# A change to a kernel

A Trainium2 kernel in raw Bass. Each change is traced through the code before it is run; then its result is given, and at the end why.

## The inputs

From the reference program:

~~~python
D_MODEL = 1024
BATCH = 1
SEQ = 512
DEPTH = 1
D_SSM = 512
SSM_GROUP = 16
N_SSM_GROUPS = D_SSM // SSM_GROUP
SSM_STATE = 64
D_ATTN = 512
HEAD_DIM = 64
N_HEADS = D_ATTN // HEAD_DIM
D_MIX = D_SSM + D_ATTN
D_IN = D_SSM + 3 * D_ATTN
MOBA_BLOCK = 256
MOBA_TOPK = 3
Q_CHUNK = 32
N_BUCKETS = 32
MAX_DISTANCE = 128
N_MEM = 256
X_HEADS = 4
X_HEAD_DIM = 128
D_X = X_HEADS * X_HEAD_DIM
D_FF = 2816
CONV_W = 3
EPS = 1e-6
NEG = -1e30
kernel_name = 'hybrid_s5_moba_memxattn_convffn'
~~~

The reference program's inputs, by name, type and shape:

~~~text
x: float32 [1, 512, 1024]
mem: float32 [1, 256, 1024]
norm_mix: float32 [1, 1024]
w_in: float32 [1, 1024, 2048]
attn_qn: float32 [1, 64]
attn_kn: float32 [1, 64]
ssm_lam_re: float32 [1, 32, 64]
ssm_lam_im: float32 [1, 32, 64]
ssm_log_step: float32 [1, 32]
ssm_b_re: float32 [1, 32, 64, 16]
ssm_b_im: float32 [1, 32, 64, 16]
ssm_c_re: float32 [1, 32, 16, 64]
ssm_c_im: float32 [1, 32, 16, 64]
ssm_d: float32 [1, 512]
ssm_w_glu: float32 [1, 512, 512]
ssm_b_glu: float32 [1, 512]
gnorm_ssm: float32 [1, 512]
gnorm_attn: float32 [1, 512]
w_out: float32 [1, 1024, 1024]
rel_bias: float32 [32, 8]
norm_xattn: float32 [1, 1024]
norm_mem: float32 [1, 1024]
x_wq: float32 [1, 1024, 512]
x_wkv: float32 [1, 1024, 1024]
x_wo: float32 [1, 512, 1024]
x_qn: float32 [1, 128]
x_kn: float32 [1, 128]
norm_ffn: float32 [1, 1024]
ffn_w_up: float32 [1, 1024, 5632]
ffn_conv_w: float32 [1, 3, 1, 5632]
ffn_conv_b: float32 [1, 5632]
ffn_w_down: float32 [1, 2816, 1024]
~~~

## The kernel

This version passes the check below. Parts that the changes do not touch are left out, as marked.

~~~python
import math
from contextlib import ExitStack
import numpy as np
import concourse.bass as bass
from concourse import mybir
T = 512
TT = T // 128
D = 1024
KD = D // 128
DS = 512
G, CG, NS = 32, 16, 64
GP = G // 2
H, HD = 8, 64
M = 256
MT = M // 128
XH, XD = 4, 128
DF = 2816
FT = DF // 128
# ... lines 19 to 21 left out
L = 8
NC = T // L
# ... lines 24 to 33 stand in the diff
    COL[_n] = _at
    _at += _k
NG = _at
U_SSM, U_Q, U_K, U_V, U_MK, U_MV = 0, 4, 8, 12, 16, 20
U_GLU, U_OUT, U_XQ, U_XO, U_UP, U_DOWN = 24, 26, 34, 38, 42, 86
U_OA = U_OUT + 4
GLU_AT = [8, 10, 12, 14]
# ... lines 41 to 58 left out
    half = NB // 2
# ... lines 60 to 70 left out
def layer(nc, A, out):
# ... lines 72 to 79 left out
    with ctx:
        def sb(name, shape, dt=f32):
            return ctx.enter_context(nc.sbuf_tensor(name, shape, dt))
        def sem(name):
            return ctx.enter_context(nc.semaphore(name))
        wring = sb("wring", [128, 4, 2, 1024], f32r)
        xs = sb("xs", [128, 2, KD, T], f32r)
        bs = sb("bs", [128, 2, 2048], f32r)
# ... lines 88 to 99 stand in the diff
        lsum = sb("lsum", [128, 48])
# ... lines 101 to 106 left out
        def region(at, *dims):
            n = int(np.prod(dims))
            v = F[:, at:at + n]
            if len(dims) == 1:
                return v
            names = "abcd"[:len(dims)]
            return v.rearrange(f"p ({' '.join(names)}) -> p {' '.join(names)}",
                               **{k: d for k, d in zip(names, dims)})
# ... lines 115 to 117 left out
        R0 = 4096
        ca = region(R0, 2, 2, QP * (L + 1) * CG)
# ... lines 120 to 126 stand in the diff
        yb = region(R0 + 10112, 512)
        bmat = region(R0 + 10112, 2, GP, CG)
        yst = region(R0 + 10624, 512)
        cmat = region(R0 + 11136, 3, GP, CG)
# ... lines 131 to 139 left out
        R1 = R0 + 12416
# ... lines 141 to 150 stand in the diff
        xbc = qk[:, 2, :]
        x3row = region(R1 + 4096, 2, D)
        vrow = region(R1 + 4096, TT, 512)
        mrow = region(R1 + 4096, 2048)
        R2 = R1 + 6144
# ... lines 156 to 158 left out
        kT = region(R2 + 2048, 4, T)
# ... lines 160 to 172 stand in the diff
        su0_out, su_out, u0_in, u_in = sem("su0_out"), sem("su_out"), sem("u0_in"), sem("u_in")
# ... lines 174 to 177 left out
        out_done = sem("out_done")
# ... lines 179 to 185 stand in the diff
        bank_full = [sem(f"bank_full{i}") for i in range(8)]
        bank_free = [sem(f"bank_free{i}") for i in range(8)]
        act_hi = sem("act_hi")
# ... lines 189 to 193 left out
        sq_done = sem("sq_done")
        ms_ready = sem("ms_ready")
# ... lines 196 to 202 stand in the diff
        w1p_ready, ca_ready = sem("w1p_ready"), sem("ca_ready")
# ... lines 204 to 216 left out
        uses, fills = {}, [0] * 8
        def use(bank, name):
# ... lines 219 to 230 stand in the diff
                for i in range(4):
                    use(6 + i % 2, f"{pre}{i}")
            for p in "qkv":
                for t in range(TT):
                    use(t, f"{p}{t}")
# ... lines 236 to 243 stand in the diff
                if s >= H and s % H == 0:
# ... lines 245 to 274 left out
            for x in range(3):
# ... lines 276 to 282 stand in the diff
        DONE.update({U_UP + j: f"f{j}" for j in range(2 * FT)})
        def wait_unit(eng, u, r=0):
# ... lines 285 to 287 left out
            else:
                eng.wait_ge(unit_used, r * 4 + sum(v not in DONE for v in range(u + 1)))
        def fill(pe, name, r=0):
            bank, n = uses[name]
            if n > 0:
                pe.wait_ge(bank_free[bank], r + n)
            return pb[bank]
        def filled(ins, name):
            ins.then_inc(bank_full[uses[name][0]], 1)
        def read(eng, name, r=0):
            bank, n = uses[name]
            eng.wait_ge(bank_full[bank], r + (n + 1))
            return pb[bank]
        def drained(ins, name):
            ins.then_inc(bank_free[uses[name][0]], 1)
        def after_drain(eng, name, r=0):
            bank, n = uses[name]
            eng.wait_ge(bank_free[bank], r + (n + 1))
# ... lines 306 to 329 left out
        w_in = A["w_in"][0].rearrange("(k p) n -> p k n", p=128)
        w_kv = A["x_wkv"][0].rearrange("(k p) n -> p k n", p=128)
        w_glu = A["ssm_w_glu"][0].rearrange("(k p) n -> p k n", p=128)
        w_out = A["w_out"][0].rearrange("(k p) n -> p k n", p=128)
        w_xq = A["x_wq"][0].rearrange("(k p) n -> p k n", p=128)
        w_xo = A["x_wo"][0].rearrange("(k p) n -> p k n", p=128)
        w_up = A["ffn_w_up"][0].rearrange("(k p) n -> p k n", p=128)
# ... lines 337 to 344 stand in the diff
            if u < U_GLU:
# ... lines 346 to 357 left out
                return w_xo[:, :, 512 * p:512 * p + 512]
# ... lines 359 to 365 stand in the diff
            return 2, 512
        def raw_unit(u):
            r = raw[:, u // 2 % 2, :]
            a, b = unit_dims(u)
            if b in (128, 256) or U_OUT <= u < U_XQ:
                v = r.rearrange("p (k n) -> p k n", k=a)
                return v[:, :, (u % 2) * b:(u % 2) * b + b]
            return r[:, (u % 2) * 1024:(u % 2) * 1024 + 1024].rearrange("p (k n) -> p k n", k=a)
        def w_unit(u, part):
            a, b = unit_dims(u)
            return wring[:, u % 4, part, :].rearrange("p (k n) -> p k n", k=a)
        def load_chunk(eng, c, r=0):
            if c >= 2:
                eng.wait_ge(hi_done, r * 4 + 2 * (c - 1))
                eng.wait_ge(lo_done, r * 4 + 2 * (c - 1))
            src = chunk_src(c, r)
            eng.dma_start(raw[:, c % 2, :].rearrange("p (k n) -> p k n", k=src.shape[1]), src)\
               .then_inc(raw_in[c % 2], 16)
        def unit_gain(u):
            if U_OA <= u < U_XQ:
                return COL["gnorm_attn"] + 2 * ((u - U_OA) // 2)
            if U_XQ <= u < U_XO:
# ... lines 388 to 397 stand in the diff
            if g is None:
                ins = nc.scalar.activation(w_unit(u, 0), raw_unit(u), ACT.Copy)
            else:
                for k in range(2):
                    ins = nc.scalar.activation(w_unit(u, 0)[:, k, :], raw_unit(u)[:, k, :], ACT.Copy,
                                               scale=gcol[:, g + k:g + k + 1])
            ins.then_inc(hi_done, 1)
        def split_lo(dve, u, r=0):
            dve.wait_ge(hi_done, r * 4 + (u + 1))
            g = unit_gain(u)
            if g is None:
                ins = nc.vector.tensor_tensor(w_unit(u, 1), raw_unit(u), w_unit(u, 0).bitcast(f32), ALU.subtract)
            else:
                for k in range(2):
                    ins = nc.vector.scalar_tensor_tensor(
                        out=w_unit(u, 1)[:, k, :], in0=raw_unit(u)[:, k, :], scalar=gcol[:, g + k:g + k + 1],
                        in1=w_unit(u, 0)[:, k, :].bitcast(f32), op0=ALU.mult, op1=ALU.subtract)
            ins.then_inc(lo_done, 1)
        def mm3(ps, lh, ll, rh, rl_, first, last):
            nc.tensor.matmul(ps, lh, rh, start=first, stop=False)
            nc.tensor.matmul(ps, lh, rl_, start=False, stop=False)
            return nc.tensor.matmul(ps, ll, rh, start=False, stop=last)
# ... lines 420 to 451 left out
        def slot_used(eng, g, x):
            if g in (NP - 2, NP - 1):
                read(eng, f"e{x}1")
            elif g < NP:
# ... lines 456 to 461 stand in the diff
        EVN = {n: i for i, (n, _, _) in enumerate(EV)}
        EVC, at = {}, 0
# ... lines 464 to 478 left out
        def row_square(act, event, t, row):
            if n_sq[0] > 0:
                act.wait_ge(sq_done, n_sq[0])
            n_sq[0] += 1
            c = EVC[event] + t
            to = {"x": junk, "me": junk}.get(event[0:2], junk_late)
            nc.scalar.activation(to[:, 0:row.shape[1]], row, ACT.Square, accum_out=sq[:, c:c + 1])\
                .then_inc(sq_done, 1)
# ... lines 487 to 531 stand in the diff
                v = scr_u.rearrange("(g c) i k -> i c g k", c=CG)
                for d in range(L):
                    sync.dma_start(ub[d * CG:(d + 1) * CG, groups, :], v[L - 1 - d][:, groups, :]).then_inc(done, 16)
# ... lines 535 to 547 left out
            def y_back(q):
# ... lines 549 to 552 left out
                for g in range(QG):
# ... lines 554 to 564 stand in the diff
# ... lines 565 to 642 left out
        def _(pool):
# ... lines 644 to 669 left out
            def sub(o, a, b):
# ... lines 671 to 679 stand in the diff
# ... lines 680 to 687 left out
            ts(c(7), c(7), TOP, -TOP, ALU.min, ALU.max).then_inc(ang_ready, 1)
# ... lines 689 to 704 left out
# ... lines 705 to 711 stand in the diff
# ... lines 712 to 725 left out
            def w1p_table(q):
                g0 = q * QP
                shape = [128, QP, L, CG]
# ... lines 729 to 734 left out
# ... lines 735 to 742 stand in the diff
                t1, t2 = view(ptmp[:, 0, :], QP, L + 1, CG), view(ptmp[:, 1, :], QP, L + 1, CG)
# ... lines 744 to 752 left out
                nc.gpsimd.tensor_tensor(o[1], t1, t2, ALU.subtract).then_inc(ca_ready, 1)
                pool.wait_ge(ca_ready, q + 1)
# ... lines 755 to 762 stand in the diff
# ... lines 763 to 829 left out
        def _(act):
# ... lines 831 to 835 left out
            def A_(o, i, f, **k):
                return nc.scalar.activation(o, i, f, **k)
            def inv_root(name):
                act.wait_ge(ms_ready, EVN[name] + 1)
# ... lines 840 to 894 stand in the diff
            drained(A_(yst[0:H, 0:384], p[0:H, 0:384], ACT.Copy), "relb")
            def evac(name, dst, src=lambda p: p[:, :]):
                drained(A_(dst, src(read(act, name)), ACT.Copy), name)
# ... lines 898 to 910 left out
            def y_out(q):
                if q >= 1:
                    act.wait_ge(sy_out[q - 1], 16)
                for b, n in enumerate("eo"):
                    drained(A_(yb.rearrange("p (a b k) -> p a b k", b=2, k=NC)[:, :, b, :],
                               read(act, f"y{n}{q}")[:, 0:QP * NC].rearrange("p (a k) -> p a k", a=QP), ACT.Copy),
                            f"y{n}{q}")
            def rows(name, dst, tiles=range(TT)):
                for t in tiles:
# ... lines 920 to 922 left out
                    if name in head_sq:
# ... lines 924 to 934 stand in the diff
            def kt_evac(t):
                c = COL["attn_kn"]
                drained(A_(kT[:, :, t * 128:(t + 1) * 128], read(act, f"kt{t}")[:, :].rearrange("p (a b) -> p a b", a=4),
# ... lines 938 to 948 left out
            A_(ph[:, 0], turn_at[0], ACT.Sin, scale=-2 * math.pi, bias=quart[:, 0:1]).then_inc(ph_ready, 1)
            kernels_in(0)
# ... lines 951 to 957 stand in the diff
            split_hi(act, 11)
# ... lines 959 to 1176 left out
        def _(dve):
# ... lines 1178 to 1183 left out
            def tt(o, a, b, op):
                return V.tensor_tensor(o, a, b, op)
            def ts(o, a, s1, s2, o1, o2):
                return V.tensor_scalar(o, a, s1, s2, o1, o2)
            def stt(o, a, s1, b, o1, o2):
                return V.scalar_tensor_tensor(out=o, in0=a, scalar=s1, in1=b, op0=o1, op1=o2)
            def lo_of(src, hi, lo, g=1.0):
                n_hi[0] += 1
                dve.wait_ge(act_hi, n_hi[0])
                return stt(lo, src, g, hi.bitcast(f32), ALU.mult, ALU.subtract)
# ... lines 1194 to 1233 left out
            V.memset(ones[:, :], 1.0).then_inc(ones_ok, 1)
            V.memset(quart[:, :], math.pi / 2)
            dve.wait_ge(ones_ok, 1)
# ... lines 1237 to 1256 stand in the diff
                link(stt(c(20), c(20), MAGIC, c(19), ALU.subtract, ALU.subtract))
                link(V.tensor_scalar_add(c(21), c(20), 96.0))
                link(V.tensor_scalar_sub(c(21), c(21), 96.0))
                link(tt(c(22), c(20), c(21), ALU.subtract))
            shape = [128, GP, NC]
            steps = kidx[:, :].unsqueeze(1).to_broadcast(shape)
            ta, tb, tc = turn_at[0], turn_at[1], ph[:, 0]
            def turns(step):
# ... lines 1265 to 1270 left out
                if step == 2:
                    link(stt(tc, tc, MAGIC, ta, ALU.subtract, ALU.subtract))
                    link(tt(tb, tb, tc, ALU.subtract))
# ... lines 1274 to 1299 stand in the diff
                b = [pw[:, i, :, m:m + 1].to_broadcast([128, GP, m]) for i in range(2)]
# ... lines 1301 to 1307 left out
                if m < 4:
# ... lines 1309 to 1348 stand in the diff
                else:
# ... lines 1350 to 1378 left out
            def transposed(pre, dst, gain, scale, tiles=range(TT)):
                for t in tiles:
                    p = read(dve, f"{pre}{t}")
                    drained(ts(dst[:, :, t * 128:(t + 1) * 128], p[:, :].rearrange("p (a b) -> p a b", a=4),
# ... lines 1383 to 1388 left out
            head_rows("q", qk, range(TT), H, HD)
# ... lines 1390 to 1396 stand in the diff
            split_lo(dve, 13)
# ... lines 1398 to 1694 left out
        def _(pe):
            def mm(o, l, r, start=True, stop=True):
                return nc.tensor.matmul(o, l, r, start=start, stop=stop)
            def tr(o, i):
                return nc.tensor.transpose(o, i, ident[0:i.shape[0], 0:i.shape[0]])
            def used(ins, u):
                if u in DONE:
# ... lines 1702 to 1718 stand in the diff
                    pe.wait_ge(lo_done, u + 1)
# ... lines 1720 to 1731 left out
            def proj_tile(u, u0, pre, t):
                rows_tile(u, u0, 4, x_tile, t, TT, f"{pre}{t}")
            def proj(u, u0, pre):
                for t in range(TT):
                    proj_tile(u, u0, pre, t)
            def mk_tile(n):
                rows_tile(U_MK + n // MT, U_MK, 4, m_tile, n % MT, MT, f"mk{n % MT}")
# ... lines 1739 to 1821 stand in the diff
# ... lines 1822 to 1849 left out
            def outputs(q):
# ... lines 1851 to 1860 left out
                for a in range(QP):
                    at = (a * (L + 1) + 1) * CG
                    for part in range(2):
                        for c in range(2):
                            half = slice(c * 64, c * 64 + 64)
                            for b in range(2):
                                rows = slice(b * NS, (b + 1) * NS)
# ... lines 1868 to 1872 left out
            def head_transposes(pre, base, src, t):
                pe.wait_ge(xn_ready, base + t + 1)
                p = fill(pe, f"{pre}{t}")
# ... lines 1876 to 1882 stand in the diff
                proj_tile(6, U_Q, "q", t)
# ... lines 1884 to 1902 left out
            for t in range(TT):
                proj_tile(12, U_V, "v", t)
                if t == 0:
# ... lines 1906 to 1912 stand in the diff
# ... lines 1913 to 2181 left out
            def down_phase(pre, g0, products):
# ... lines 2183 to 2188 left out
                for x in range(products):
                    for t in range(2):
                        down_product(g0 + NP - 2, x, t, pb[E_BANK[x][t]], False, False)
# ... lines 2192 to 2208 stand in the diff
    aps["buckets"] = nc.dram_tensor("in_buckets", (NB + 1, 384), mybir.dt.float32, kind="ExternalInput").ap()
# ... lines 2210 to 2213 left out
~~~

## The check

Each version is built for the chip and then run in the instruction-level simulator with its race detector on. The run must end, and the outputs must be finite and agree with the reference within bounds. A version can fail by a data race, a semaphore race, a deadlock, NaN or inf, wrong values, a read of memory that it has not written, or a refusal by the build. The simulator fills memory that was never written with NaN and refuses most reads of bytes that still belong to an earlier tile.

## Change 1, to the kernel above

~~~diff
--- before.py
+++ after.py
@@ -24,10 +24,10 @@
 QG = 8
 NQ = G // QG
 QP = QG // 2
+PIECES = [(0, 1), (1, 1), (2, 2), (4, 2), (6, 2)]
 GAINS = [("norm_xattn", 8), ("norm_mem", 8), ("norm_ffn", 8), ("gnorm_ssm", 4),
          ("gnorm_attn", 4), ("ssm_d", 4), ("ssm_b_glu", 4), ("x_qn", 1), ("x_kn", 1),
          ("attn_qn", 1), ("attn_kn", 1)]
-N_GAIN = len(GAINS) + 2
 COL = {}
 _at = 0
 for _n, _k in GAINS:
@@ -88,12 +88,11 @@
         raw = sb("raw", [128, 2, 2048])
         ident = sb("ident", [128, 128])
         ones = sb("ones", [128, 1])
-        lsrow = sb("lsrow", [GP, 2])
         relb = sb("relb", [NB + 1, H])
-        gcol = sb("gcol", [128, NG])
-        ccol = sb("ccol", [128, 4, 2 * FT])
-        lam = sb("lam", [128, 3 * GP])
-        nmix = sb("nmix", [128, KD])
+        cols = sb("cols", [128, NG + 8 * FT])
+        gcol, ccol_flat = cols[:, 0:NG], cols[:, NG:NG + 8 * FT]
+        first = sb("first", [128, KD + 3 * GP])
+        nmix, lam = first[:, 0:KD], first[:, KD:KD + 3 * GP]
         sp = sb("sp", [128, 24, GP])
         pw = sb("pw", [128, 2, GP, L + 1])
         nmx = sb("nmx", [128, 64])
@@ -120,7 +119,6 @@
         kt = region(R0 + 3328, QG, 128)
         toep = region(R0 + 4352, QG, 128)
         ub = region(R0 + 5376, G, NC)
-        craw = region(R0 + 5376, 2, 4, 128)
         zb = region(R0 + 7424, 2, QP, NC)
         dtmp = region(R0 + 7936, 4, QP, NC)
         ptmp = region(R0 + 8960, 2, 576)
@@ -141,10 +139,7 @@
         uT = region(R1, NQ, T)
         xv = region(R1, MT, 512)
         yT = region(R0 + 5376, NQ, T)
-        grow = region(R0 + 7936, 128)[0:NG]
-        nrow = region(R0 + 8832, 128)[0:KD]
-        crow = region(R0 + 8064, 2, 128)[0:88]
-        prow = region(R0 + 8320, 3, 128)[0:GP]
+        xt = region(0, KD, T)
         qk = region(R1 + 2048, TT, 512)
         sg = region(R1 + 2048, 4, 512)
         gffn = region(0, D)
@@ -160,13 +155,14 @@
         head_sq = {"q": pbuf, "k": kT}
         xr = region(R2, TT, D)
         cv = region(R2, 4, T)
-        memr = mrow.rearrange("p (t d) -> p t d", t=MT)
-        ccol_flat = ccol[:, :, :].rearrange("p a b -> p (a b)")
+        memT = mrow.rearrange("p (k t) -> p k t", k=KD)
+        memr = region(R2 + 2048, MT, D)
         pb = [ctx.enter_context(nc.psum_tensor(f"pb{i}", [128, 512], f32)) for i in range(8)]
         raw_in = [sem("raw_in0"), sem("raw_in1")]
-        first_in = sem("first_in")
+        piece_in = [sem(f"piece_in{i}") for i in range(len(PIECES))]
+        k0_hi, u_hi, u_lo, u_ready = sem("k0_hi"), sem("u_hi"), sem("u_lo"), sem("u_ready")
         x_in = [sem(f"x_in{t}") for t in range(TT)]
-        mem_in, conv_in = sem("mem_in"), sem("conv_in")
+        mem_in, memt_in = sem("mem_in"), sem("memt_in")
         par_in, gain_in = sem("par_in"), sem("gain_in")
         c_in, b_in, relb_in = sem("c_in"), sem("b_in"), sem("relb_in")
         tab_out, scr_out, bias_in = sem("tab_out"), sem("scr_out"), sem("bias_in")
@@ -179,7 +175,7 @@
         ident_ok, zero_ok, ones_ok = sem("ident_ok"), sem("zero_ok"), sem("ones_ok")
         half_ok, far_zero = sem("half_ok"), sem("far_zero")
         gq_ready = sem("gq_ready")
-        step_row, relb_ok = sem("step_row"), sem("relb_ok")
+        relb_ok = sem("relb_ok")
         dve_step, act_step, pool_step = sem("dve_step"), sem("act_step"), sem("pool_step")
         hi_done, lo_done = sem("hi_done"), sem("lo_done")
         unit_used = sem("unit_used")
@@ -196,7 +192,7 @@
         rs_ready, pow_ready = sem("rs_ready"), sem("pow_ready")
         xn_ready = sem("xn_ready")
         xr_ready, x2r_ready = sem("xr_ready"), sem("x2r_ready")
-        nrow_in, lre_ready = sem("nrow_in"), sem("lre_ready")
+        lre_ready, cneg_ready = sem("lre_ready"), sem("cneg_ready")
         stp_ready, sa_ready, mag_ready = sem("stp_ready"), sem("sa_ready"), sem("mag_ready")
         ang_ready, sin_ready = sem("ang_ready"), sem("sin_ready")
         den_ready, turn_ready, ph_ready = sem("den_ready"), sem("turn_ready"), sem("ph_ready")
@@ -219,12 +215,7 @@
             uses[name] = (bank, fills[bank])
             fills[bank] += 1
         def plan():
-            use(4, "nmix"); use(5, "lam")
-            for b in range(4):
-                use(b, f"xa{b}")
-            for b in range(4):
-                use(4 + b, f"xc{b}")
-            use(6, "cr"); use(7, "cm"); use(4, "xb"); use(5, "par"); use(6, "relb")
+            use(4, "xb"); use(6, "relb")
             for m in range(4):
                 use(m, f"u{m}")
             def four(pre):
@@ -236,8 +227,8 @@
             for q in range(NQ):
                 use(4, f"w1r{q}"); use(5, f"w1i{q}"); use(6, f"ka{q}"); use(7, f"kb{q}")
                 use(4, f"vr{q}"); use(5, f"vi{q}")
-                if q > 0:
-                    four(("qt", "m", "kt")[q - 1])
+                if q in (1, 3):
+                    four(("qt", "", "kt")[q - 1])
                 use(6, f"ye{q}"); use(7, f"yo{q}")
             for s in range(TT * H):
                 use(3 + s % 2, f"sc{s}"); use(5 + s % 2, f"pt{s}")
@@ -276,7 +267,7 @@
                 for t in range(2):
                     use(E_BANK[x][t], f"d{x}{t}")
         plan()
-        DONE = {m: f"u{m}" for m in range(4)}
+        DONE = {U_SSM + 3: "u3"}
         DONE.update({U_Q + 3: "q3", U_K + 3: "k3", U_V + 3: "v3", U_MK + 3: "mk1", U_MV + 3: "mv1",
                      U_GLU: "z1", U_GLU + 1: "z3", U_OUT + 2: "g30", U_OUT + 3: "g31",
                      U_OA + 2: "o30", U_OA + 3: "o31", U_XQ + 3: "qx3", U_XO + 1: "w30", U_XO + 3: "w31"})
@@ -337,8 +328,6 @@
         w_dn = A["ffn_w_down"][0].rearrange("(k p) n -> p k n", p=128)
         def chunk_src(c, r=0):
             u = 2 * c
-            if u < U_Q:
-                return w_in[:, :, 256 * c:256 * c + 256]
             if u < U_MK:
                 p, j = (u - U_Q) // 4, (u - U_Q) // 2 % 2
                 return w_in[:, 4 * j:4 * j + 4, DS * (p + 1):DS * (p + 2)]
@@ -359,7 +348,7 @@
             i, p = (u - U_UP) // 4, (u - U_UP) // 2 % 2
             return w_up[:, :, bass.ds(r * 256 + (DF * p + 256 * i), 256)]
         def unit_dims(u):
-            if u < U_Q or U_UP <= u < U_DOWN:
+            if U_UP <= u < U_DOWN:
                 return 8, 128
             if U_GLU <= u < U_OUT:
                 return 4, 256
@@ -388,10 +377,7 @@
                 return COL["norm_xattn"] + 2 * (u - U_XQ)
             return None
         def split_hi(act, u, r=0):
-            if u == 0:
-                act.wait_ge(first_in, 16)
-            else:
-                act.wait_ge(raw_in[u // 2 % 2], r * 16 + 16 * (u // 4 + 1))
+            act.wait_ge(raw_in[u // 2 % 2], r * 16 + 16 * (u // 4))
             if u >= 4:
                 wait_unit(act, u - 4, r)
             g = unit_gain(u)
@@ -456,6 +442,10 @@
                 eng.wait_ge(down_used, 4 * g + x + 1)
             else:
                 eng.wait_ge(down_used, 4 * (NP - 2) + 3 * (g - NP) + x + 1)
+        def piece_raw(k, n):
+            return raw[:, k // 4, k % 4 * 512:(k % 4 + n) * 512]
+        def piece_w(part, k, n):
+            return wring[:, k // 2, part, k % 2 * 512:(k % 2 + n) * 512]
         EV = [("x", TT, D), ("mem", MT, D), ("q", TT * H, HD), ("k", TT * H, HD), ("mk", MT * XH, XD),
               ("ss", TT, DS), ("ya", TT, DS), ("x2", TT, D)]
         EV += [(f"qx{t}", XH, XD) for t in range(TT)] + [(f"x3{t}", 1, D) for t in range(TT)]
@@ -487,45 +477,36 @@
         block = ctx.enter_context(nc.Block())
         @block.sync
         def _(sync):
-            sync.dma_start(nrow[:, :], A["norm_mix"][0].rearrange("(a n) -> a n", n=128)).then_inc(nrow_in, 16)
-            for half in range(2):
-                for t in (2 * half, 2 * half + 1):
-                    sync.dma_start(xr[:, t, :], A["x"][0, t * 128:(t + 1) * 128, :]).then_inc(x_in[t], 16)
-                sync.dma_start(raw_unit(half), w_in[:, :, 128 * half:128 * half + 128])\
-                    .then_inc(raw_in[0] if half else first_in, 16)
-            load_chunk(sync, 1)
-            for i, part in enumerate(("ssm_b_re", "ssm_b_im")):
-                sync.dma_start(bmat[:, i], A[part][0].rearrange("(a b) n c -> (b n) a c", b=2)).then_inc(b_in, 16)
-            for i, part in enumerate(("ssm_c_re", "ssm_c_im")):
-                for half in range(2):
-                    sync.dma_start(craw[:, i, :, half * NS:(half + 1) * NS],
-                                   A[part][0].rearrange("(a g) c n -> (g c) a n", a=4)).then_inc(c_in, 16)
+            def piece_load(i):
+                k, n = PIECES[i]
+                sync.dma_start(xt[:, k:k + n, :],
+                               A["xt"][k * 128:(k + n) * 128, :].rearrange("(k p) t -> p k t", p=128))\
+                    .then_inc(piece_in[i], 16)
+                if i > 0:
+                    sync.dma_start(piece_raw(k, n).rearrange("p (k n) -> p k n", k=n), w_in[:, k:k + n, 0:DS])\
+                        .then_inc(piece_in[i], 16)
+            def x_load(t):
+                sync.dma_start(xr[:, t, :], A["x"][0, t * 128:(t + 1) * 128, :]).then_inc(x_in[t], 16)
+            for i in range(3):
+                piece_load(i)
+            sync.dma_start(bmat.rearrange("p i a c -> p (i a c)"), A["ssm_b"]).then_inc(b_in, 16)
+            x_load(0)
+            x_load(1)
+            piece_load(3)
+            piece_load(4)
+            x_load(2)
+            x_load(3)
             load_chunk(sync, 2)
+            sync.dma_start(cmat[:, 0:2].rearrange("p i a c -> p (i a c)"), A["ssm_c"]).then_inc(c_in, 16)
+            load_chunk(sync, 3)
+            sync.dma_start(cols[:, :], A["cols"]).then_inc(gain_in, 16)
             sync.dma_start(relb[0:NB, :], A["rel_bias"]).then_inc(relb_in, 16)
             sync.dma_start(qk[0:NB + 1, 3, 0:384], A["buckets"]).then_inc(relb_in, 16)
-            n_gain = 0
-            for name, k in GAINS:
-                r = COL[name]
-                src = A[name][0]
-                if name in ("attn_qn", "attn_kn"):
-                    for i in range(2):
-                        sync.dma_start(grow[r:r + 1, i * HD:(i + 1) * HD], src.rearrange("(a n) -> a n", a=1))\
-                            .then_inc(gain_in, 16)
-                        n_gain += 1
-                else:
-                    sync.dma_start(grow[r:r + k, :], src.rearrange("(a n) -> a n", n=128)).then_inc(gain_in, 16)
-                    n_gain += 1
-            assert n_gain == N_GAIN
+            sync.wait_ge(sq_done, TT)
             for t in range(MT):
                 sync.dma_start(memr[:, t, :], A["mem"][0, t * 128:(t + 1) * 128, :]).then_inc(mem_in, 16)
-            cw = A["ffn_conv_w"][0].rearrange("w o (a n) -> w (o a) n", n=128)
-            sync.dma_start(crow[0:44, 0, :], cw[0]).then_inc(conv_in, 16)
-            sync.dma_start(crow[44:88, 0, :], cw[1]).then_inc(conv_in, 16)
-            sync.dma_start(crow[0:44, 1, :], cw[2]).then_inc(conv_in, 16)
-            sync.dma_start(crow[44:88, 1, :], A["ffn_conv_b"][0].rearrange("(a n) -> a n", n=128)).then_inc(conv_in, 16)
-            load_chunk(sync, 3)
             def u_write(q):
-                after_drain(sync, f"u{q}")
+                sync.wait_ge(u_ready, q + 1)
                 sync.dma_start(scr_u[q * 128:(q + 1) * 128].rearrange("p i k -> p (i k)"), uT[:, q, :])\
                     .then_inc(su_out if q else su0_out, 16)
             def u_read(groups, done):
@@ -554,11 +535,11 @@
                     sync.dma_start(yst[g * CG:(g + 1) * CG, :].rearrange("p (j k) -> p j k", j=L), v[g])\
                         .then_inc(y_in[q], 16)
             u_write(0)
-            after_drain(sync, "cm")
             sync.wait_ge(su0_out, 16)
             u_read(slice(0, QG), u0_in)
             for q in range(1, NQ):
                 u_write(q)
+            sync.dma_start(memT, A["memt"].rearrange("(k p) t -> p k t", p=128)).then_inc(memt_in, 16)
             after_drain(sync, "relb")
             sync.dma_start(scr_t.rearrange("(h y) -> h y", h=H), yst[0:H, 0:384]).then_inc(tab_out, 16)
             t_load(0)
@@ -671,9 +652,6 @@
                 return nc.gpsimd.tensor_tensor(o, a, b, ALU.subtract)
             def ts(o, a, s1, s2, o1, o2):
                 return nc.gpsimd.tensor_scalar(o, a, s1, s2, o1, o2)
-            pool.wait_ge(hi_done, 1)
-            nc.gpsimd.tensor_tensor(w_unit(0, 1), raw_unit(0), w_unit(0, 0).bitcast(f32), ALU.subtract)\
-                .then_inc(lo_done, 1)
             c = lambda i: sp[:, i, :]
             ab_re, ab_im, a_im = pw[:, 0, :, 1], pw[:, 1, :, 1], lam[:, GP:2 * GP]
             pool.wait_ge(lre_ready, 1)
@@ -705,7 +683,7 @@
             pool.wait_ge(den_ready, 1)
             mul(c(0), c(15), c(12))
             link(mul(c(1), c(17), c(12)))
-            pool.wait_ge(b_in, 32)
+            pool.wait_ge(b_in, 16)
             t1, t2 = view(ptmp[:, 0, :], GP, CG), view(ptmp[:, 1, :], GP, CG)
             fb = [sp[:, i, :].unsqueeze(2).to_broadcast([128, GP, CG]) for i in (0, 1)]
             link(cmul(bb[:, 0], bb[:, 1], fb[0], fb[1], bmat[:, 0], bmat[:, 1], t1, t2))
@@ -735,8 +713,8 @@
             def ca_table(q):
                 g0 = q * QP
                 if q == 0:
-                    after_drain(pool, "cr")
-                    after_drain(pool, "cm")
+                    pool.wait_ge(c_in, 16)
+                    pool.wait_ge(cneg_ready, 1)
                 if q >= 2:
                     after_drain(pool, f"yo{q - 2}")
                 shape = [128, QP, L + 1, CG]
@@ -755,8 +733,7 @@
             w1p_table(0)
             ca_table(0)
             pow_event(EVN["mem"])
-            pool.wait_ge(sq_done, TT)
-            read(pool, "xc3")
+            pool.wait_ge(sq_done, TT + MT)
             w1p_table(1)
             pool.wait_ge(ph_ready, 1)
             ca_table(1)
@@ -840,55 +817,49 @@
                 w = EV[EVN[name]][1]
                 link(A_(rt[:, 0, 0:w], ev(ms, name), ACT.Ln))
                 A_(ev(rs, name), rt[:, 0, 0:w], ACT.Exp, scale=-0.5).then_inc(rs_ready, 1)
-            def x_half_hi(half, ds):
-                for d in ds:
-                    p = read(act, f"x{'ac'[half]}{d // 2}")
-                    A_(xs[:, 0, d, half * 256:half * 256 + 256], p[:, d % 2 * 256:d % 2 * 256 + 256], ACT.Copy,
-                       scale=nmix[:, d:d + 1]).then_inc(act_hi, 1)
-            lam_rows = [A[n][0].rearrange("(a b) n -> a (b n)", b=2) for n in ("ssm_lam_re", "ssm_lam_im")]
-            act.dma_start(prow[:, 0, :], lam_rows[0]).then_inc(par_in, 16)
-            act.dma_start(prow[:, 1, :], lam_rows[1]).then_inc(par_in, 16)
-            act.dma_start(lsrow[:, :], A["ssm_log_step"][0].rearrange("(a b) -> a b", b=2)).then_inc(par_in, 16)
-            LOW, HIGH = range(4), range(4, KD)
-            split_hi(act, 0)
-            after_drain(act, "nmix")
-            x_half_hi(0, LOW)
-            after_drain(act, "lam")
+            def piece_hi(i):
+                k, n = PIECES[i]
+                act.wait_ge(piece_in[i], 32)
+                ins = A_(piece_w(0, k, n), piece_raw(k, n), ACT.Copy)
+                ins.then_inc(hi_done if i else k0_hi, 1)
+                for d in range(k, k + n):
+                    ins = A_(xs[:, 0, d, :], xt[:, d, :], ACT.Copy, scale=nmix[:, d:d + 1])
+                ins.then_inc(u_hi, 1)
+            def x_square(t):
+                act.wait_ge(x_in[t], 16)
+                row_square(act, "x", t, xr[:, t, :])
+            act.dma_start(first[:, :], A["first"]).then_inc(par_in, 16)
+            act.dma_start(piece_raw(0, 1), w_in[:, 0, 0:DS]).then_inc(piece_in[0], 16)
+            act.wait_ge(par_in, 16)
             A_(sp[:, 2, :], lam[:, 2 * GP:3 * GP], ACT.Exp).then_inc(stp_ready, 1)
-            x_half_hi(0, HIGH)
-            split_hi(act, 1)
-            x_half_hi(1, LOW)
+            piece_hi(0)
             act.wait_ge(sa_ready, 1)
             A_(sp[:, 5, :], sp[:, 3, :], ACT.Exp)
             A_(sp[:, 6, :], sp[:, 3, :], ACT.Exp, scale=float(L)).then_inc(mag_ready, 1)
+            piece_hi(1)
+            piece_hi(2)
             act.wait_ge(ang_ready, 1)
             A_(sp[:, 8, :], sp[:, 7, :], ACT.Sin)
             A_(sp[:, 10, :], sp[:, 7, :], ACT.Sin, scale=0.5).then_inc(sin_ready, 1)
-            x_half_hi(1, HIGH)
-            split_hi(act, 2)
-            split_hi(act, 3)
-            for t in range(TT):
-                act.wait_ge(x_in[t], 16)
-                row_square(act, "x", t, xr[:, t, :])
+            x_square(0)
+            x_square(1)
+            piece_hi(3)
+            piece_hi(4)
+            x_square(2)
+            x_square(3)
             split_hi(act, U_Q)
-            for i, name in enumerate(("cr", "cm")):
-                p = read(act, name)
-                for half in range(2):
-                    rows = slice(half * NS, (half + 1) * NS)
-                    src = p[rows, :].rearrange("p (a b c) -> p a b c", b=2, c=CG)[:, :, half, :]
-                    ins = A_(cmat[rows, i], src, ACT.Copy)
-                    if i == 0:
-                        ins = A_(cmat[rows, 2], src, ACT.Copy, scale=-1.0)
-                drained(ins, name)
+            act.wait_ge(c_in, 16)
+            A_(cmat[:, 2], cmat[:, 0], ACT.Copy, scale=-1.0).then_inc(cneg_ready, 1)
+            by_step = lambda a: a.rearrange("p (k i) -> p i k", i=L)
+            steps_first = lambda a: a.rearrange("p (i k) -> p i k", i=L)
+            for m in range(4):
+                drained(A_(steps_first(uT[:, m, :]), by_step(read(act, f"u{m}")[:, :]), ACT.Copy), f"u{m}")
+            split_hi(act, U_Q + 1)
+            drained(A_(steps_first(xbc), by_step(read(act, "xb")[:, :]), ACT.Copy), "xb")
             act.wait_ge(mem_in, 16 * MT)
             for t in range(MT):
                 row_square(act, "mem", t, memr[:, t, :])
-            drained(A_(xbc, read(act, "xb")[:, :], ACT.Copy), "xb")
-            split_hi(act, U_Q + 1)
-            p = read(act, "par")
-            A_(gcol[:, :], p[:, 0:NG], ACT.Copy)
-            drained(A_(ccol[:, :, :], p[:, 64:64 + 176].rearrange("p (a b) -> p a b", a=4), ACT.Copy), "par")
-            after_drain(act, "par")
+            act.wait_ge(gain_in, 16)
             c = COL["attn_qn"]
             A_(gq[:, :], gcol[:, c:c + 1], ACT.Copy, scale=HD ** -0.5).then_inc(gq_ready, 1)
             p = read(act, "relb")
@@ -924,11 +895,11 @@
                         ins = A_(head_sq[name][:, t, :], p[:, :], ACT.Square, scale=rs[:, c:c + 1])
                     drained(ins, f"{name}{t}")
             def m_hi(i):
-                p = read(act, f"m{i}")
-                for j in range(2):
-                    c = COL["norm_mem"] + 2 * i + j
-                    A_(bs[:, 0, i * 512 + j * M:i * 512 + (j + 1) * M], p[:, j * M:(j + 1) * M], ACT.Copy,
-                       scale=gcol[:, c:c + 1]).then_inc(act_hi, 1)
+                if i == 0:
+                    act.wait_ge(memt_in, 16)
+                for k in (2 * i, 2 * i + 1):
+                    c = COL["norm_mem"] + k
+                    A_(bs[:, 0, k * M:(k + 1) * M], memT[:, k, :], ACT.Copy, scale=gcol[:, c:c + 1]).then_inc(act_hi, 1)
             def qt_evac(t):
                 p = read(act, f"qt{t}")[:, :].rearrange("p (a b) -> p a b", a=4)
                 drained(A_(qT[:, :, t * 128:(t + 1) * 128], p, ACT.Copy, scale=gq[:, 0:1]), f"qt{t}")
@@ -951,7 +922,7 @@
             load_chunk(act, 5)
             split_hi(act, 8)
             split_hi(act, 9)
-            after_drain(act, "u3")
+            act.wait_ge(u_ready, 4)
             rows("q", qk)
             split_hi(act, 10)
             inv_root("q")
@@ -1237,20 +1208,18 @@
             one = ones[:, 0:1].to_broadcast([128, NC])
             V.tensor_tensor_scan(kidx[:, :], one, one, -1.0, ALU.mult, ALU.add)
             V.memset(relb[NB:NB + 1, :], NEG).then_inc(relb_ok, 1)
-            p = read(dve, "nmix")
-            drained(V.tensor_copy(nmix[:, :], p[:, 0:KD]), "nmix")
-            after_drain(dve, "nmix")
             c = lambda i: sp[:, i, :]
-            def x_half_lo(half, ds):
-                for d in ds:
-                    at = slice(half * 256, half * 256 + 256)
-                    p = read(dve, f"x{'ac'[half]}{d // 2}")
-                    if d % 2 == 0:
-                        dve.wait_ge(act_hi, n_hi[0] + 2)
-                    ins = lo_of(p[:, d % 2 * 256:d % 2 * 256 + 256], xs[:, 0, d, at], xs[:, 1, d, at],
-                                nmix[:, d:d + 1])
-                    if d % 2 == 1:
-                        drained(ins, f"x{'ac'[half]}{d // 2}")
+            def piece_lo(i):
+                k, n = PIECES[i]
+                dve.wait_ge(hi_done if i else k0_hi, max(1, i))
+                ins = tt(piece_w(1, k, n), piece_raw(k, n), piece_w(0, k, n).bitcast(f32), ALU.subtract)
+                if i > 0:
+                    ins.then_inc(lo_done, 1)
+                dve.wait_ge(u_hi, i + 1)
+                for d in range(k, k + n):
+                    ins = stt(xs[:, 1, d, :], xt[:, d, :], nmix[:, d:d + 1], xs[:, 0, d, :].bitcast(f32),
+                              ALU.mult, ALU.subtract)
+                ins.then_inc(u_lo, 1)
             def turn_step():
                 link(V.tensor_scalar_mul(c(19), c(7), L / (2 * math.pi)))
                 link(V.tensor_scalar_add(c(20), c(19), MAGIC))
@@ -1274,26 +1243,18 @@
                 if step == 3:
                     link(ts(tb, tb, 0.4999999, -0.4999999, ALU.min, ALU.max))
                     stt(ta, tb, -1.0, tb, ALU.mult, ALU.max).then_inc(turn_ready, 1)
-            LOW, HIGH = range(4), range(4, KD)
-            dve.wait_ge(par_in, 48)
-            V.tensor_copy(prow[:, 2, :].rearrange("p (b n) -> p b n", b=2),
-                          lsrow[:, :].unsqueeze(2).to_broadcast([GP, 2, NS])).then_inc(step_row, 1)
-            p = read(dve, "lam")
-            drained(V.tensor_copy(lam[:, :], p[:, 0:3 * GP]), "lam")
-            after_drain(dve, "lam")
+            dve.wait_ge(par_in, 16)
             V.tensor_scalar_min(c(11), lam[:, 0:GP], -1e-4).then_inc(lre_ready, 1)
-            x_half_lo(0, LOW)
-            x_half_lo(0, HIGH)
-            dve.wait_ge(lo_done, 1)
-            split_lo(dve, 1)
-            x_half_lo(1, LOW)
+            piece_lo(0)
+            piece_lo(1)
             dve.wait_ge(lre_ready, 1)
             tt(c(12), c(11), c(11), ALU.mult)
             link(tt(c(23), lam[:, GP:2 * GP], lam[:, GP:2 * GP], ALU.mult))
             link(tt(c(12), c(12), c(23), ALU.add))
             V.reciprocal(c(12), c(12)).then_inc(den_ready, 1)
-            x_half_lo(1, HIGH)
-            split_lo(dve, 2)
+            piece_lo(2)
+            dve.wait_ge(ang_ready, 1)
+            turn_step()
             dve.wait_ge(ab_ready, 1)
             for m in (1, 2, 4):
                 t = [turn_at[0][:, :, i * 4:i * 4 + m] for i in range(4)]
@@ -1309,40 +1270,34 @@
                     link(last)
                 else:
                     last.then_inc(pw_ready, 1)
+            piece_lo(3)
+            piece_lo(4)
             dve.wait_ge(sq_done, TT)
             mean_sq("x")
-            dve.wait_ge(ang_ready, 1)
-            turn_step()
-            split_lo(dve, 3)
             dve.wait_ge(pw_ready, 1)
             turns(0)
+            split_lo(dve, U_Q)
             turns(1)
-            split_lo(dve, U_Q)
+            split_lo(dve, U_Q + 1)
+            def u_scale(m):
+                if m == 0:
+                    after_drain(dve, "xb")
+                after_drain(dve, f"u{m}")
+                tt(uT[:, m, :], uT[:, m, :], xbc, ALU.mult).then_inc(u_ready, 1)
+            for m in range(4):
+                u_scale(m)
             dve.wait_ge(sq_done, TT + MT)
             mean_sq("mem")
-            after_drain(dve, "xb")
-            by_step = lambda a: a.rearrange("p (k i) -> p i k", i=L)
-            def u_evac(m):
-                p = read(dve, f"u{m}")
-                drained(tt(uT[:, m, :].rearrange("p (i k) -> p i k", i=L), by_step(p[:, :]), by_step(xbc), ALU.mult),
-                        f"u{m}")
-            u_evac(0)
-            u_evac(1)
-            u_evac(2)
-            split_lo(dve, 5)
-            u_evac(3)
             turns(2)
             split_lo(dve, 6)
             turns(3)
             split_lo(dve, 7)
             def m_lo(i):
-                p = read(dve, f"m{i}")
-                dve.wait_ge(act_hi, n_hi[0] + 2)
-                for j in range(2):
-                    cc = COL["norm_mem"] + 2 * i + j
-                    at = slice(i * 512 + j * M, i * 512 + (j + 1) * M)
-                    ins = lo_of(p[:, j * M:(j + 1) * M], bs[:, 0, at], bs[:, 1, at], gcol[:, cc:cc + 1])
-                drained(ins, f"m{i}")
+                if i == 0:
+                    dve.wait_ge(memt_in, 16)
+                for k in (2 * i, 2 * i + 1):
+                    cc, at = COL["norm_mem"] + k, slice(k * M, (k + 1) * M)
+                    lo_of(memT[:, k, :], bs[:, 0, at], bs[:, 1, at], gcol[:, cc:cc + 1])
             def scan(q):
                 if q == 0:
                     dve.wait_ge(ph_ready, 1)
@@ -1390,7 +1345,7 @@
             split_lo(dve, 11)
             scan(1)
             split_lo(dve, 12)
-            after_drain(dve, "par")
+            dve.wait_ge(gain_in, 16)
             b = COL["ssm_b_glu"]
             V.tensor_scalar_mul(hbglu[:, :], gcol[:, b:b + 4], 0.5).then_inc(hb_ready, 1)
             root("mem", mem_ready)
@@ -1702,17 +1657,6 @@
                     filled(ins, DONE[u])
                 else:
                     ins.then_inc(unit_used, 1)
-            def cols_unit(u, kts, xhi, bank_names, halfway=None):
-                pe.wait_ge(lo_done, u + 1)
-                wh, wl = w_unit(u, 0), w_unit(u, 1)
-                for i, name in enumerate(bank_names):
-                    p = fill(pe, name)
-                    for k in range(kts):
-                        at = slice(i * 128, (i + 1) * 128)
-                        last = mm3(p[:, :], wh[:, k, at], wl[:, k, at], xhi(0, k), xhi(1, k), k == 0, k == kts - 1)
-                        if halfway is not None and k == kts // 2 - 1:
-                            halfway()
-                    filled(last, name)
             def rows_tile(u, u0, units, act_tile, t, tiles, name):
                 j = u - u0
                 if t == 0:
@@ -1739,83 +1683,43 @@
             def mv_tile(n):
                 rows_tile(U_MV + n // MT, U_MV, 4, m_tile, n % MT, MT, f"mv{n % MT}")
             pe.wait_ge(ident_ok, 1)
-            def x_transposes(t):
-                pe.wait_ge(x_in[t], 16)
-                half, name = t // 2, f"x{'ac'[t // 2]}"
-                for d in range(KD):
-                    p = pb[4 * half + d // 2]
-                    if t % 2 == 0 and d % 2 == 0:
-                        fill(pe, f"{name}{d // 2}")
-                    at = d % 2 * 256 + t % 2 * 128
-                    last = tr(p[:, at:at + 128], xr[:, t, d * 128:(d + 1) * 128])
-                    if t % 2 == 1 and d % 2 == 1:
-                        filled(last, f"{name}{d // 2}")
-            def u_half(u, half):
-                if half == 0:
-                    pe.wait_ge(lo_done, u + 1)
-                    fill(pe, f"u{u}")
-                at, p = slice(half * 256, half * 256 + 256), pb[uses[f"u{u}"][0]]
-                for d in range(KD):
-                    if u == 0 and d % 2 == 0:
-                        after_drain(pe, f"x{'ac'[half]}{d // 2}")
-                    last = mm3(p[:, at], w_unit(u, 0)[:, d, :], w_unit(u, 1)[:, d, :], xs[:, 0, d, at], xs[:, 1, d, at],
-                               d == 0, d == KD - 1)
-                if half == 1:
-                    filled(last, f"u{u}")
-            pe.wait_ge(nrow_in, 16)
-            p = fill(pe, "nmix")
-            filled(tr(p[:, 0:KD], nrow[:, :]), "nmix")
-            for i in range(12):
+            for i in range(7):
                 mm(pb[7][:, 0:128], ident[:, :], ident[:, :])
-            x_transposes(0)
-            pe.wait_ge(par_in, 48)
-            pe.wait_ge(step_row, 1)
-            p = fill(pe, "lam")
-            for i in range(3):
-                last = tr(p[:, i * GP:(i + 1) * GP], prow[:, i, :])
-            filled(last, "lam")
-            for t in range(1, TT):
-                x_transposes(t)
-            for half in range(2):
-                for u in range(2):
-                    u_half(u, half)
-            def u_unit(m, halfway=None):
-                cols_unit(U_SSM + m, KD, lambda part, k: xs[:, part, k, :], [f"u{m}"], halfway)
+            def u_pass(m, k, n):
+                w = [piece_w(part, k, 1)[:, m * 128:(m + 1) * 128] for part in range(2)]
+                lh, rh = ((w[0], xs[:, 0, k, :]), (w[0], xs[:, 1, k, :]), (w[1], xs[:, 0, k, :]))[n]
+                return nc.tensor.matmul(pb[uses[f"u{m}"][0]][:, :], lh, rh, start=k == 0 and n == 0,
+                                        stop=k == KD - 1 and n == 2)
+            for i, (k0, n) in enumerate(PIECES):
+                if i == 0:
+                    pe.wait_ge(u_hi, 1)
+                    for m in range(4):
+                        fill(pe, f"u{m}")
+                        u_pass(m, 0, 0)
+                pe.wait_ge(u_lo, i + 1)
+                for k in range(k0, k0 + n):
+                    for m in range(4):
+                        for a in range(1 if k == 0 else 0, 3):
+                            last = u_pass(m, k, a)
+                        if k == KD - 1:
+                            filled(last, f"u{m}")
+                if 1 <= i < len(PIECES) - 1:
+                    last.then_inc(unit_used, 1)
             def token_factors(name, event):
                 p = fill(pe, name)
                 for t in range(TT):
                     cc = EVC[event] + t
                     last = mm(p[:, t * 128:(t + 1) * 128], rs[:, cc:cc + 1].to_broadcast([128, 128]), ident[:, :])
                 filled(last, name)
-            u_unit(2)
-            pe.wait_ge(c_in, 16 * 4)
-            for i, name in enumerate(("cr", "cm")):
-                p = fill(pe, name)
-                for a in range(4):
-                    last = tr(p[:, a * 128:(a + 1) * 128], craw[:, i, a, :])
-                filled(last, name)
-            def x_factors():
-                pe.wait_ge(xr_ready, 1)
-                token_factors("xb", "x")
-            u_unit(3, x_factors)
-            pe.wait_ge(gain_in, 16 * N_GAIN)
-            pe.wait_ge(conv_in, 16 * 4)
-            p = fill(pe, "par")
-            tr(p[:, 0:NG], grow[:, :])
-            tr(p[:, 64:152], crow[:, 0, :])
-            filled(tr(p[:, 152:240], crow[:, 1, :]), "par")
+            for t in range(TT):
+                proj_tile(4, U_Q, "q", t)
+                if t == 1:
+                    pe.wait_ge(xr_ready, 1)
+                    token_factors("xb", "x")
             pe.wait_ge(relb_in, 32)
             pe.wait_ge(relb_ok, 1)
             p = fill(pe, "relb")
             filled(mm(p[0:H, 0:384], relb[:, :], qk[0:NB + 1, 3, 0:384]), "relb")
-            def m_transposes(i):
-                if i == 0:
-                    pe.wait_ge(mem_in, 16 * MT)
-                p = fill(pe, f"m{i}")
-                for j in range(4):
-                    at = slice((2 * i + j // 2) * 128, (2 * i + j // 2 + 1) * 128)
-                    last = tr(p[:, j * 128:(j + 1) * 128], memr[:, j % 2, at])
-                filled(last, f"m{i}")
             def weights_in(q):
                 pe.wait_ge(w1p_ready, q + 1)
                 for i, n in enumerate("ri"):
@@ -1876,7 +1780,6 @@
                 for a in range(4):
                     last = tr(p[:, a * 128:(a + 1) * 128], src[:, t, a * 128:(a + 1) * 128])
                 filled(last, f"{pre}{t}")
-            proj(4, U_Q, "q")
             weights_in(0)
             proj(5, U_Q, "q")
             for t in range(TT):
@@ -1906,7 +1809,6 @@
                     states_in(2)
             for t in range(TT):
                 proj_tile(13, U_V, "v", t)
-                m_transposes(t)
             for t in range(TT):
                 proj_tile(14, U_V, "v", t)
                 if t == 1:
@@ -2192,17 +2094,36 @@
                         filled(down_product(g0 + NP - 1, x, t, pb[E_BANK[x][t]], False, True), f"{pre}{x}{t}")
             down_phase("e", 0, 4)
             down_phase("d", NP, 3)
-INPUTS = ["x", "mem", "norm_mix", "w_in", "attn_qn", "attn_kn", "ssm_lam_re", "ssm_lam_im", "ssm_log_step",
-          "ssm_b_re", "ssm_b_im", "ssm_c_re", "ssm_c_im", "ssm_d", "ssm_w_glu", "ssm_b_glu", "gnorm_ssm",
-          "gnorm_attn", "w_out", "rel_bias", "norm_xattn", "norm_mem", "x_wq", "x_wkv", "x_wo", "x_qn",
-          "x_kn", "norm_ffn", "ffn_w_up", "ffn_conv_w", "ffn_conv_b", "ffn_w_down"]
+INPUTS = ["x", "mem", "w_in", "ssm_w_glu", "w_out", "rel_bias", "x_wq", "x_wkv", "x_wo", "norm_ffn", "ffn_w_up",
+          "ffn_w_down"]
+def columns(a):
+    return a.reshape(-1, 128).T
+def group_pairs(a, order):
+    return a.reshape((GP, 2) + a.shape[1:]).transpose(order).reshape(128, -1)
+def laid_out(inputs):
+    lam = [group_pairs(inputs[n][0], (1, 2, 0)) for n in ("ssm_lam_re", "ssm_lam_im")]
+    steps = np.repeat(inputs["ssm_log_step"][0].reshape(GP, 2).T, NS, axis=0)
+    gains = []
+    for name, k in GAINS:
+        g = inputs[name][0]
+        gains.append(columns(np.tile(g, 2) if name in ("attn_qn", "attn_kn") else g))
+    conv = [columns(inputs["ffn_conv_w"][0, i, 0]) for i in range(3)] + [columns(inputs["ffn_conv_b"][0])]
+    return {
+        "xt": inputs["x"][0].T,
+        "memt": inputs["mem"][0].T,
+        "first": np.concatenate([columns(inputs["norm_mix"][0])] + lam + [steps], axis=1),
+        "cols": np.concatenate(gains + conv, axis=1),
+        "ssm_b": np.concatenate([group_pairs(inputs[n][0], (1, 2, 0, 3)) for n in ("ssm_b_re", "ssm_b_im")], axis=1),
+        "ssm_c": np.concatenate([group_pairs(inputs[n][0], (1, 3, 0, 2)) for n in ("ssm_c_re", "ssm_c_im")], axis=1),
+    }
 def kernel(**inputs):
     import concourse.bacc as bacc
     from concourse.bass_utils import run_bass_kernel_spmd
     nc = bacc.Bacc("TRN2", target_bir_lowering=False, num_devices=1, dynamic_dma_scratch_size=4096)
     arrays, aps = {}, {}
-    for name in INPUTS:
-        a = np.ascontiguousarray(inputs[name])
+    inputs = {name: np.asarray(a) for name, a in inputs.items()}
+    for name, a in [(name, inputs[name]) for name in INPUTS] + list(laid_out(inputs).items()):
+        a = np.ascontiguousarray(a)
         arrays[f"in_{name}"] = a
         aps[name] = nc.dram_tensor(f"in_{name}", a.shape, mybir.dt.from_np(a.dtype), kind="ExternalInput").ap()
     arrays["in_buckets"] = bucket_table()
~~~

### Trace

1. Hunks in order.
- PIECES added, N_GAIN removed.
- `gcol`/`ccol_flat` become slices of `cols` [128,220]; `nmix`/`lam` become slices of `first` [128,56].
- `craw`, `grow`, `nrow`, `crow`, `prow` go; `xt = region(0, KD, T)` is new.
- `memT` takes `mrow`; `memr` moves to R2+2048.
- Semaphores: `piece_in`, `k0_hi`, `u_hi`, `u_lo`, `u_ready`, `memt_in`, `cneg_ready` in; `first_in`, `conv_in`, `step_row`, `nrow_in` out.
- PSUM plan loses nmix, lam, xa, xc, cr, cm, par and m; DONE keeps only u3 of units 0 to 3.
- `split_hi` count drops by 16.
- Sync, Pool, Activation, Vector and PE streams are rewritten at the start; host arrays `xt`, `memt`, `first`, `cols`, `ssm_b`, `ssm_c` are new.

2. Piece addresses. `piece_raw`: k=0 gives raw[0] 0:512, k=1 512:1024, k=2 with n=2 1024:2048, k=4 raw[1] 0:1024, k=6 raw[1] 1024:2048. `piece_w`: k=0 and 1 share ring slot 0; k=2, 4, 6 take slots 1, 2, 3. No overlap and nothing past 1024.

3. Load counts. Piece 0 receives 16 from Sync (xt) and 16 from Activation (`w_in[:, 0, 0:DS]`); pieces 1 to 4 receive two 16s from Sync. Could partial counts meet the wait? `act.wait_ge(piece_in[i], 32)` is the total of all increments on that semaphore, so only full landing meets it. The Trainium skill's DMA page warns about two DMAs sharing a semaphore at an intermediate value; 32 is not one.

4. hi_done and lo_done. Piece 0 uses `k0_hi`; pieces 1 to 4 give hi_done 1 to 4, and lo_done likewise, so unit 4 brings 5, as `split_lo` expects. `dve.wait_ge(hi_done if i else k0_hi, max(1, i))` gives 1, 1, 2, 3, 4. load_chunk(2) waits for both at 2, meaning pieces 1 and 2, with piece 0 earlier on the same FIFO engines: raw[0] is done. load_chunk(3) waits for 4: raw[1] is done.

5. raw_in. Chunk 2 is now the first increment of raw_in[0]. u=4 waits 16·1=16, u=6 waits raw_in[1] at 16, u=8 waits 32. Chunks 0 and 1 no longer increment, so the shift matches.

6. unit_used. `if 1 <= i < len(PIECES) - 1` fires at i=1, 2, 3. Unit 4 waits for unit 0 at count 1 (k=0 and 1 consumed, slot 0); unit 5 at 2 (slot 1); unit 6 at 3 (slot 2); unit 7 goes through DONE's u3, whose fill follows k=7 (slot 3). Later sums count three more entries and three more increments.

7. PE passes. After u_hi ≥ 1, `u_pass(m, 0, 0)` starts banks 0 to 3 with the high parts only. u_lo ≥ 1 then covers k=0, a=1, 2; the middle piece k=2, 3 waits for 3; the last waits for 5, and u0 to u3 fill at k=7. The weight low part precedes the u_lo increment on the strict-FIFO Vector queue. Each bank holds one group with one start, so no `has_written` clearing crosses groups.

8. Bank plan. Bank 4: xb (0), w1r0 (1). Bank 6: relb, then ka0. Bank 7's first use is kb0, after only the warm-up matmuls on PE. Bank 5 starts at w1i0. `("qt", "", "kt")[q - 1]` for q=1, 3 yields qt and kt. q0 in bank 0 waits for u0's drain, now by Activation. The visible references to removed names are gone.

9. u evacuation. Activation writes `steps_first(uT)` and `steps_first(xbc)` from `by_step` of PSUM. Is the product still in (i k) order? Vector multiplies the two flat rows in that same order, as the old code stored it. `after_drain` on u{m} and xb precedes it; `sync.wait_ge(u_ready, q + 1)` precedes each write out. xbc lives in qk[2], and `act.wait_ge(u_ready, 4)` stands before `rows("q", qk)`. The bucket row qk[3] is read by the relb matmul before PE reaches unit 7.

10. memr over xr tiles 2 and 3. Transposes of xr are gone; the visible readers are the four squares. `sync.wait_ge(sq_done, TT)` precedes the mem DMA. Pool's w1p_table(1) now waits for TT+MT, which covers the mem squares.

11. memT shares bytes with vrow. The mem path used to end in PE transposes issued during unit 13; now Vector's `m_lo` reads memT directly. Does v's evacuation wait for `m_lo(3)`? v fills after unit 15, which needs split_lo(15); the order of the `m_lo` calls against split_lo(15) is in left-out lines. PE shows no separate wait for bs, which suggests `m_lo` precedes split_lo(16) at least. This stays open.

12. xt at region 0 to 4096. Lines 115 to 117 and the definitions of `turn_at` and `junk` are left out, so whether early scratch sits there cannot be read. Vector writes `turn_at` before piece_lo(3) reads xt; only a hidden overlap would break it.

13. turn_step moves before ab_ready, beside Pool's left-out trigonometry. It writes c(19) to c(22); visible Pool lines use c(0), c(1), c(7), c(12), c(15), c(17). No collision in print.

14. act_hi: x increments and x `lo_of` calls vanish together; mem gives 8 increments and 8 calls. `lo_of` waits for n_hi, so m_lo follows m_hi, itself after Activation's gain_in wait, which covers gcol.

15. Deadlock walk. Sync: pieces, then chunk 2 on lo_done 2. Vector reaches piece_lo(2) after den. Activation's sa_ready needs Pool's lre_ready and stp_ready, both issued before any piece wait. ang_ready precedes Vector's turn_step, then ab_ready, pw_ready, mean_sq("x"). Pool's ca_table(0) waits for c_in (Sync, after chunk 2) and cneg (Activation, after split_hi(4)); split_hi(4) needs unit_used 1, from PE piece 1. xb needs xr_ready, whose source sits on left-out lines but depended on mean_sq("x") before too. No cycle appears.

16. Host layouts. GAINS sum to 44, conv 4·44=176, total 220. `first` is 8+16+16+16=56 in the order re, im, step. ssm_b is (b n)(a c), and ssm_c by (1,3,0,2) is (b n)(a c); both match bmat and cmat. cmat[2] is the negated real part, as before. The conv order w0, w1, w2, bias equals the old par columns.

17. Weighing. Counters, banks and layouts close. The riskiest new access is Vector's read of memT against v rows in the same bytes, closed only by an unprinted order; next is xt's overlap with unprinted regions. What stands in print forecasts a pass, with a data race the likeliest failure.

Verdict before the run: it passes the check (chance of passing: 76 in 100).

### Result

The version passed the check. It also gave the right result on a Trainium2 chip.

## Why change 1 passed

A near version deadlocked:

~~~text
DeadlockException: Deadlock detected!
simulate(): machine quiescent with 8 timeline(s) still parked — deadlock:
  Core 0: SP waits for ACT, ACT waits for SP.
  The program has branches, so an instruction said to be still to come may never run.
  Core 0: SP is stuck at I-67 (EventSemaphore, just before kernel.py:371): hi_done (Sem153) is 0 and must be >= 2. ACT I-833 (Activation, kernel.py:385) would add 1, but comes 1 instruction after I-832, where ACT is stuck; 49 more instructions would add to it.
[cut]
~~~

From that version to this one:

~~~diff
--- before.py
+++ after.py
@@ -161,5 +161,5 @@
         raw_in = [sem("raw_in0"), sem("raw_in1")]
         piece_in = [sem(f"piece_in{i}") for i in range(len(PIECES))]
-        u_hi, u_lo, u_ready = sem("u_hi"), sem("u_lo"), sem("u_ready")
+        k0_hi, u_hi, u_lo, u_ready = sem("k0_hi"), sem("u_hi"), sem("u_lo"), sem("u_ready")
         x_in = [sem(f"x_in{t}") for t in range(TT)]
         mem_in, memt_in = sem("mem_in"), sem("memt_in")
@@ -822,5 +822,5 @@
                 act.wait_ge(piece_in[i], 32)
                 ins = A_(piece_w(0, k, n), piece_raw(k, n), ACT.Copy)
-                ins.then_inc(u_hi, 1)
+                ins.then_inc(hi_done if i else k0_hi, 1)
                 for d in range(k, k + n):
                     ins = A_(xs[:, 0, d, :], xt[:, d, :], ACT.Copy, scale=nmix[:, d:d + 1])
@@ -1212,9 +1212,9 @@
             def piece_lo(i):
                 k, n = PIECES[i]
-                dve.wait_ge(u_hi, 2 * i + 1)
+                dve.wait_ge(hi_done if i else k0_hi, max(1, i))
                 ins = tt(piece_w(1, k, n), piece_raw(k, n), piece_w(0, k, n).bitcast(f32), ALU.subtract)
                 if i > 0:
                     ins.then_inc(lo_done, 1)
-                dve.wait_ge(u_hi, 2 * i + 2)
+                dve.wait_ge(u_hi, i + 1)
                 for d in range(k, k + n):
                     ins = stt(xs[:, 1, d, :], xt[:, d, :], nmix[:, d:d + 1], xs[:, 0, d, :].bitcast(f32),
@@ -1693,5 +1693,5 @@
             for i, (k0, n) in enumerate(PIECES):
                 if i == 0:
-                    pe.wait_ge(u_hi, 2)
+                    pe.wait_ge(u_hi, 1)
                     for m in range(4):
                         fill(pe, f"u{m}")
~~~

The place most easily broken is the handshake that releases `raw` to the later chunks. `load_chunk` waits for `hi_done` and `lo_done` at `2 * (c - 1)`: 2 for chunk 2, 4 for chunk 3. Units 0 to 3, which used to supply those counts, are now pieces. In `piece_hi`, `ins.then_inc(hi_done if i else k0_hi, 1)` supplies four `hi_done` increments, one for each of pieces 1 to 4.

In the near version that instruction incremented `u_hi` instead, so no piece raised `hi_done`. The message shows SP stuck with `hi_done` at 0, needing 2, while the next increment, ACT I-833, comes after I-832, where ACT is stuck. Likely I-832 is at `split_hi(act, U_Q)`, whose `raw_in[0]` wait for 16 needs the chunk SP has not issued. SP waits for ACT and ACT for SP.

The other hunks declare `k0_hi`, move the first wait of `piece_lo` from `u_hi` to `hi_done` or `k0_hi`, and renumber the remaining `u_hi` waits, since `u_hi` now rises once per piece. Keeping piece 0 on `k0_hi` also matters: a fifth `hi_done` would let `split_lo(dve, U_Q)`, which waits for 5, pass before `split_hi` of unit 4 (not run).

The deciding rule, that a wait needs enough increments reachable without it, comes from the code and the message.

The trace in hindsight. The forecast was right. Step 4 decided it: "pieces 1 to 4 give hi_done 1 to 4", which is the count the near version lacked. Step 15 has a false attribution, "Pool's lre_ready and stp_ready": Vector increments the first at `V.tensor_scalar_min(...)`, Activation the second, and Pool waits for both. The absence of a cycle still holds. That walk also names only `lo_done 2` for chunk 2; the `hi_done` half rests on step 4. Steps 11, 12, 13 and 15 rested partly on left-out lines. The pass settles, for the simulator, the order of `memT` reads against `vrow` writes, the overlap of `xt` with hidden regions, the early `turn_step` and the source of `xr_ready`; the chip's right result shows no harm there.

To carry over. When a loader's first units are replaced by another loading scheme, recount every semaphore that later `load_chunk` and `split_lo` waits use, and check that each wait's increments can be issued without the load it holds back.
